# A change to a kernel

A Trainium2 kernel in raw Bass. Each change is traced through the code before it is run; then its result is given, and at the end why.

## The inputs

From the reference program:

~~~python
D_MODEL = 1024
BATCH = 1
SEQ = 1024
DEPTH = 1
DEC_BATCH = 8
DEC_SEQ = 16
PAST_LEN = 1024
CHUNK = 64
GMLP_CHUNK = 128
GMLP_WIDTH = D_MODEL // 2
GMLP_HEADS = 4
GMLP_HEAD_DIM = GMLP_WIDTH // GMLP_HEADS
SSM_WIDTH = D_MODEL - GMLP_WIDTH
SSM_GROUP = 16
SSM_GROUPS = SSM_WIDTH // SSM_GROUP
SSM_STATE = 64
MIX_WIDTH = GMLP_WIDTH + SSM_WIDTH
IN_WIDTH = 2 * GMLP_WIDTH + SSM_WIDTH
N_EXPERTS = 16
N_EXPERT_GROUPS = 4
EXPERTS_PER_GROUP = N_EXPERTS // N_EXPERT_GROUPS
TOP_K = 2
D_EXPERT = D_MODEL // 2
EPS = 1e-6
DT_MIN = 1e-3
DT_MAX = 1e-1
kernel_name = 'hybrid_gmlp_s5_moe_stream_step'
F32 = jnp.float32
~~~

The reference program's inputs, by name, type and shape:

~~~text
x_prompt: float32 [1, 1024, 1024]
x_sample: float32 [8, 16, 1024]
c_prompt: float32 [1, 1024]
c_sample: float32 [8, 1024]
state_s5_re: float32 [1, 8, 32, 64]
state_s5_im: float32 [1, 8, 32, 64]
w_ada: float32 [1, 1024, 6144]
b_ada: float32 [1, 6144]
g_norm_mix: float32 [1, 1024]
g_norm_ffn: float32 [1, 1024]
w_in: float32 [1, 1024, 1536]
gmlp_v_gain: float32 [1, 512]
gmlp_w_spatial: float32 [1, 4, 128, 128]
gmlp_b_spatial: float32 [1, 4, 128]
s5_a_re: float32 [1, 32, 64]
s5_a_im: float32 [1, 32, 64]
s5_log_dt: float32 [1, 32]
s5_b_re: float32 [1, 32, 64, 16]
s5_b_im: float32 [1, 32, 64, 16]
s5_c_re: float32 [1, 32, 16, 64]
s5_c_im: float32 [1, 32, 16, 64]
s5_d: float32 [1, 32, 16]
s5_w_glu: float32 [1, 512, 512]
s5_b_glu: float32 [1, 512]
w_out: float32 [1, 1024, 1024]
w_router: float32 [1024, 16]
b_router: float32 [16]
w_gate: float32 [1, 16, 1024, 512]
w_up: float32 [1, 16, 1024, 512]
w_down: float32 [1, 16, 512, 1024]
g_final: float32 [1024]
~~~

## The kernel

This version passes the check below. Parts that the changes do not touch are left out, as marked.

~~~python
import math
from contextlib import ExitStack
import concourse.bass as bass
from concourse import mybir
ALU = mybir.AluOpType
ACT = mybir.ActivationFunctionType
AX = mybir.AxisListType
F32 = mybir.dt.float32
I32 = mybir.dt.int32
BF16 = mybir.dt.bfloat16
F32R = mybir.dt.float32r
P = 128
D = 1024
KD = D // P
SEQ, DB, DS = 1024, 8, 16
NT = (SEQ + DB * DS) // P
TP = SEQ // P
TOK = NT * P
NC = 1 + DB
CG = 32
GW = D // 2
GH = 4
KG = GW // P
SG, SQ, SS = 32, 16, 64
PR = SG // 2
L = 8
CH = TOK // L
CP = SEQ // L
SB = 2
NE, NG, EG = 16, 4, 4
DE = D // 2
KE = DE // P
BN = 192
HB = BN // 2
REST = BN - P
CAP = TOK
ROUNDS = CAP // BN
EXTRA = 2 * TOK // (BN + 1)
MAXB = NE + EXTRA
SLOTS, SLW = 2 * KE + KE, D
EPS = 1e-6
PI = math.pi
TWO_PI_HI = 6.28125
TWO_PI_MID = 0.0019340515136718750
TWO_PI_LO = 2 * math.pi - TWO_PI_HI - TWO_PI_MID
assert CAP % BN == 0 and L * SQ == P and 2 * REST == P
def hybrid_step(nc, x_prompt, x_sample, c_prompt, c_sample, state_re, state_im, w_ada, b_ada, g_mix, g_ffn,
# ... lines 48 to 51 left out
    with ctx:
        def sb(name, shape, dt=F32):
            return ctx.enter_context(nc.sbuf_tensor(name, shape, dt))
        def sem(name):
            return ctx.enter_context(nc.semaphore(name))
        ctx.enter_context(nc.allow_non_contiguous_dma(reason="small parameter tables"))
        ub_d = nc.dram_tensor("ub_scratch", (GW, L, CH), F32).ap()
        y_d = nc.dram_tensor("y_scratch", (GW, L, CH), F32).ap()
        h2_d = nc.dram_tensor("h2_scratch", (TOK, D), F32).ap()
        list_d = nc.dram_tensor("list_scratch", (MAXB * BN, 1), I32).ap()
        ys_d = nc.dram_tensor("expert_rows", (MAXB * BN, D), F32).ap()
        sizes = dict(RA=9216, RB=4608, RC=4608, RD=2304, RE=4608, RF=4608, RG=4096, RT=2560, RW=12288)
        arena_at = -(-nc.sbuf_base // 32) * 32
        arena = sb("arena", [P, sum(sizes.values())])
# ... lines 66 to 70 left out
        def area(region, start, *shape, parts=P):
            n = math.prod(shape)
            a = off[region] + start
            flat = arena[0:parts, a:a + n]
            if len(shape) == 1:
                return flat
            names = ["i", "j", "k", "l"][:len(shape)]
            return flat.rearrange("p (" + " ".join(names) + ") -> p " + " ".join(names),
                                  **dict(zip(names[1:], shape[1:])))
        ring = area("RW", 0, 3, KD, 512)
        hT = area("RA", 0, KD, TOK)
        E = area("RW", 0, 2, PR, P)
        H = area("RD", 0, 2, 2, SB, CH)
# ... lines 84 to 90 left out
        U = area("RE", 0, SG, CH)
        yT = area("RA", 0, KG, L * CH)
        W = area("RF", 0, 2, PR, L + 1, SQ)
        X1 = area("RE", 0, NT, D)
        MT = area("RG", 0, SG, P)
# ... lines 96 to 116 left out
        KT = area("RE", 0, SG, P, parts=SQ)
# ... lines 118 to 127 left out
        XR = area("RB", 0, 2, D, parts=HB)
        OUT = area("RB", 2048, D)
        OUT_REST = area("RB", 3072, D, parts=REST)
# ... lines 131 to 134 left out
        def rounded(name, region, start, *shape, dt=F32R):
            return nc.alloc_sbuf_tensor_at(name, [P, *shape], dt, offset=arena_at + 4 * (off[region] + start))
# ... lines 137 to 153 left out
        WO_PIECES = [(0, 0), (0, 2), (0, 4), (0, 6), (1, 4), (1, 6), (1, 0), (1, 2)]
        SLICE_ORDER = [("gate", 0), ("up", 0), ("gate", 1), ("up", 1), ("gate", 2), ("up", 2), ("gate", 3), ("up", 3)] \
            + [("down", f) for f in range(KE)]
        YA = area("RW", 0, 4, 2, D)
# ... lines 158 to 173 left out
        LP = sb("LP", [P, 2, PR, L + 1])
        LR = sb("LR", [P, 2, PR, L])
# ... lines 176 to 201 left out
        b64 = area("RC", 2560, 32, parts=1)
        at_place = area("RT", 0, NT * BN).bitcast(BF16).rearrange("p (j n) -> p j n", n=BN)
        in_block = area("RG", D, 2 * NT, MAXB)
        num = area("RG", 2 * D, 2 * NT * MAXB).bitcast(BF16).rearrange("p (r j n) -> p r j n", r=2, n=MAXB)
        blk = area("RG", 3 * D, 2 * NT)
        list_i = area("RG", 3 * D + 64, BN, parts=MAXB).bitcast(I32)
        B = [ctx.enter_context(nc.psum_tensor(f"bank{i}", [P, 512], F32)) for i in range(6)]
        V = ctx.enter_context(nc.psum_tensor("bank67", [P, 2, 512], F32))
        B += [V[:, 0, :], V[:, 1, :]]
        names = ("setup_ps ada_used xr_v xr_s ld_x4 vn_mid diag_done comb_taken dt_wide route_dve route_pe ld_ws ys_zero idx_seen wide_in ws_zero ld_gain ld_vec ld_s5 ld_c ld_mlp ld_x0 ld_x1 ld_x2 ld_x3 ld_w0 "
                 "ld_w1 ld_w2 ld_xres consts zeroed cond_t cond_done w_table kt_ps kt_sb "
                 "kt_done mt_placed ada_rows ada_ps ada_sb am_done sq_done x_norm xt_ps ht_sb_v ht_sb_s "
                 "ub_ps ub_sb ub_out0 ub_out1 u_in v_ps v_gelu v_done v_out uu_ps u_sb e_done g_nat g_ps g_sb "
                 "v5_ps v5_used h_done ws_done mix_ps mix_sb y_ps y_sb y_out y_in glu_ps sig_sb b_done bc_ps "
                 "bc_sb wo_ps wo_used x1_done ss_done h2_rows h2_out0 h2_out1 h2t_ps h2t_sb lg_ps exp_done "
                 "wv_hi_done wv_lo_done hmh_done hml_done wo_hi_done wo_lo_done mh_done ml_done "
                 "place_done list_sb list_out tab_done idx_in rows_in xt2_ps xt2_sb gate_done "
                 "up_done he_full silu_done he_done w_used hi_done lo_done xh_done down_ps out_sb out_d rows_free "
                 "out_main rest_sb he_rest comb_in0 comb_in1 comb_in2 comb_in3 comb_used fin_ss fin_rs "
                 "fin_done y_done0 y_done1 y_done2 y_done3 fs_sb fs_out chain_v chain_s chain_g wdiag "
                 "dt_in mg_in stats_v std_v mod_all").split()
        S = {n: sem(n) for n in names}
        LDS = [sem(f"ld_slice{n}") for n in range(SLOTS)]
        block = ctx.enter_context(nc.Block())
        def chained(eng, s):
            count = [0]
            def link(ins):
                count[0] += 1
                ins.then_inc(s, 1)
                eng.wait_ge(s, count[0])
            return link
        def cols(w, c):
            return w.rearrange("(k p) n -> p k n", p=P)[:, :, c * 512:(c + 1) * 512]
        WSRC = {"ada": w_ada[0], "in": w_in[0], "glu": w_glu[0], "out": w_out[0]}
        SLOT_OF = {("ada", 0): 0, ("ada", 1): 1, ("ada", 2): 2, ("ada", 3): 0, ("in", 2): 1, ("in", 1): 2, ("in", 0): 1,
                   **{("ada", c): 2 for c in range(4, 12)}, ("glu", 0): 0, ("out", 0): 1, ("out", 1): 2}
        LDW = [S["ld_w0"], S["ld_w1"], S["ld_w2"]]
        LANDINGS = {item: 16 * [i for i in SLOT_OF if SLOT_OF[i] == slot].index(item) + 16 for item, slot in SLOT_OF.items()}
        def arrived(eng, item):
            eng.wait_ge(LDW[SLOT_OF[item]], LANDINGS[item])
            return ring[:, SLOT_OF[item]]
        U_OF_STEP = [(1,), (2, 3), (4,), (5,), (6,), (7, 8), (9,), (10, 11)]
        MIX_OF_STEP = [(), (), (0,), (1,), (2,), (), (3, 4), (5,)]
        IN_TURN = [("u", 0)] + [item for s in range(len(U_OF_STEP)) for item in
                                [("u", n) for n in U_OF_STEP[s]] + [("mix", t) for t in MIX_OF_STEP[s]]] + [("mix", t) for t in (6, 7, 8)]
        def turn_bank(item):
            return B[4 + IN_TURN.index(item) % 2]
        def bank_free(eng, item):
            at = IN_TURN.index(item)
            if at < 2:
                eng.wait_ge(S["v_gelu"], NT)
            else:
                kind, n = IN_TURN[at - 2]
                eng.wait_ge(S["u_sb" if kind == "u" else "mix_sb"], n + 1)
        def ada_bank(c):
            return B[4 + c % 2] if c < 4 else B[0]
        x_rows = x_prompt[0].rearrange("(t p) d -> t p d", p=P)
        xs_rows = x_sample.rearrange("b s d -> (b s) d")
        def x_tile(t):
            return x_rows[t] if t < TP else xs_rows
        def c_rows(eng, r, c_in):
            for h in range(2):
                for a_in in range(2):
                    src = c_in[0, 16 * h:16 * h + 16].rearrange("(gg a) q p -> a gg q p", a=2)[a_in]
                    eng.dma_start(crow[:, 2 * r + h, SS * a_in:SS * a_in + SS], src).then_inc(S["ld_c"], 16)
        @block.sync
        def _(sp):
            sp.dma_start(rows[0:8, 0], c_prompt.rearrange("a (k p) -> (a k) p", p=P)).then_inc(S["ld_vec"], 16)
            sp.dma_start(rows[8:72, 0], c_sample.rearrange("a (k p) -> (a k) p", p=P)).then_inc(S["ld_vec"], 16)
            sp.dma_start(rows[0:48, 1], b_ada.rearrange("a (k p) -> (a k) p", p=P)).then_inc(S["ld_mlp"], 16)
            sp.dma_start(rows[48:56, 1], g_mix.rearrange("a (k p) -> (a k) p", p=P)).then_inc(S["ld_mlp"], 16)
            sp.dma_start(rows[56:64, 1], g_ffn.rearrange("a (k p) -> (a k) p", p=P)).then_inc(S["ld_mlp"], 16)
            sp.dma_start(rows[64:68, 1], b_glu.rearrange("a (k p) -> (a k) p", p=P)).then_inc(S["ld_mlp"], 16)
            def load(kind, c, dst=None):
                slot = SLOT_OF[kind, c]
                sp.dma_start(ring[:, slot] if dst is None else dst, cols(WSRC[kind], c)).then_inc(LDW[slot], 16)
            load("ada", 0)
            load("ada", 1)
            load("ada", 2)
            sp.wait_ge(S["ada_used"], 1)
            load("ada", 3)
            sp.wait_ge(S["ada_used"], 2)
            load("in", 2)
            sp.wait_ge(S["ada_used"], 3)
            load("in", 1, wv_raw[:, :, :])
            sp.wait_ge(S["ub_ps"], 12)
# ... lines 288 to 290 left out
            for s in range(L):
                sp.dma_start(MT[SQ * s:SQ * s + SQ, :, SQ * s:P], KT[:, :, 0:P - SQ * s]).then_inc(S["mt_placed"], 16)
            sp.wait_ge(S["mt_placed"], 16 * L)
            sp.wait_ge(S["ub_out0"], 16 * KG // 2)
            sp.wait_ge(S["ub_out1"], 16 * KG // 2)
            for s in range(L):
                sp.dma_start(U[SQ * s:SQ * s + SQ], ub_d[:, s].rearrange("(g q) c -> q g c", q=SQ)).then_inc(S["u_in"], 16)
            sp.wait_ge(S["v_ps"], NT)
            load("ada", 4)
            def y_store(s):
                sp.wait_ge(S["y_sb"], s + 1)
                for pos in range(L):
                    sp.dma_start(y_d[64 * s:64 * s + 64, pos].rearrange("(g q) c -> q g c", q=SQ),
                                 U[SQ * pos:SQ * pos + SQ, 4 * s:4 * s + 4]).then_inc(S["y_out"], 16)
            def y_load(j):
                sp.dma_start(yT[:, j], y_d[P * j:P * j + P].rearrange("p s c -> p (s c)")).then_inc(S["y_in"], 16)
            for s in range(PR // SB):
                if s:
                    y_store(s - 1)
                if s < 7:
                    sp.wait_ge(S["ada_used"], 5 + s)
                    load("ada", 5 + s)
            sp.wait_ge(S["uu_ps"], 12)
            load("out", 0, wo_raw[0][:, :, :])
            sp.wait_ge(S["y_out"], 16 * L * 7)
            for j in range(KG - 1):
                y_load(j)
            y_store(7)
            load("glu", 0, ring[:, 0, 0:4])
            sp.wait_ge(S["y_out"], 16 * L * 8)
            y_load(KG - 1)
            sp.wait_ge(S["ada_used"], 12)
            load("out", 1, wo_raw[1][:, :, :])
            sp.dma_start(X1[:, 0:TP], x_prompt[0].rearrange("(t p) d -> p t d", p=P)).then_inc(S["ld_xres"], 16)
            sp.dma_start(X1[:, TP], xs_rows).then_inc(S["ld_xres"], 16)
            def slices(e, used):
                for n, (kind, f) in enumerate(SLICE_ORDER):
                    if used is not None:
                        sp.wait_ge(S["w_used"], used + n + 1)
                    if kind == "down":
                        sp.dma_start(w_raw[n], w_down[0, e].rearrange("a (f p) n -> p (a f) n", p=P)[:, f]).then_inc(LDS[n], 16)
                    else:
                        w = w_gate if kind == "gate" else w_up
                        src = w[0, e].rearrange("a (k p) n -> p (a k) n", p=P)[:, :, P * f:P * f + P]
                        sp.dma_start(w_raw[n].rearrange("p (k n) -> p k n", k=KD), src).then_inc(LDS[n], 16)
# ... lines 336 to 353 left out
        def _(gp):
# ... lines 355 to 360 left out
            g.memset(eps[:, :], EPS).then_inc(S["consts"], 1)
            gp.dma_start(arow[0:PR, 0], a_re[0].rearrange("(g a) p -> g (a p)", a=2)).then_inc(S["ld_s5"], 16)
            gp.dma_start(arow[0:PR, 1], a_im[0].rearrange("(g a) p -> g (a p)", a=2)).then_inc(S["ld_s5"], 16)
            gp.dma_start(dtnat[0:PR], log_dt[0].rearrange("(g a) -> g a", a=2)).then_inc(S["ld_s5"], 16)
            gp.dma_start(dqnat[0:SG], d_skip[0]).then_inc(S["ld_s5"], 16)
            for r, (s_in, b_in) in enumerate(((state_re, b_re), (state_im, b_im))):
                gp.dma_start(srow[:, r], s_in[0].rearrange("b (g a) p -> (b g) (a p)", a=2)).then_inc(S["ld_s5"], 16)
                gp.dma_start(bnat[:, r], b_in[0].rearrange("(g a) p q -> (a p) g q", a=2)).then_inc(S["ld_s5"], 16)
            c_rows(gp, 0, c_re)
            c_rows(gp, 1, c_im)
# ... lines 371 to 376 left out
            g.affine_select(out=tri[:, :], in_=tri[:, :], compare_op=ALU.is_gt, fill=0.0, base=0,
                            pattern=[[1, P]], channel_multiplier=-1).then_inc(S["consts"], 1)
            gp.wait_ge(S["ld_s5"], 16 * 8)
            g.tensor_copy(dtrow[0:PR], dtnat[0:PR].unsqueeze(2).to_broadcast([PR, 2, SS])).then_inc(S["dt_wide"], 1)
            g.memset(MT, 0.0).then_inc(S["zeroed"], 1)
            g.iota(ebase[:, :], pattern=[[BN, NE]], base=0, channel_multiplier=0, allow_small_or_imprecise_dtypes=True).then_inc(S["zeroed"], 1)
            g.iota(iot[:, :], pattern=[[1, EXTRA]], base=0, channel_multiplier=0, allow_small_or_imprecise_dtypes=True).then_inc(S["zeroed"], 1)
            g.iota(etab[:, :], pattern=[[1, NE]], base=0, channel_multiplier=0, allow_small_or_imprecise_dtypes=True).then_inc(S["zeroed"], 1)
            for dst, pattern, base, each in ((tok_low[:, :], [[0, 1]], 0, 1), (tok_high[:, :, :], [[0, 2], [P, NT]], 0, 0)):
                g.iota(dst, pattern=pattern, base=base, channel_multiplier=each, allow_small_or_imprecise_dtypes=True).then_inc(S["zeroed"], 1)
            gp.wait_ge(S["w_table"], 1)
            for s in range(PR // SB):
                sl = slice(SB * s, SB * s + SB)
                if s == 0:
                    gp.wait_ge(S["v_ps"], NT)
                else:
                    gp.wait_ge(S["g_ps"], s)
                for r in range(2):
                    lam0 = LR[:, 0, sl].unsqueeze(3).to_broadcast([P, SB, L, SQ])
                    lam1 = LR[:, 1, sl].unsqueeze(3).to_broadcast([P, SB, L, SQ])
                    b0 = bb[:, r, sl].unsqueeze(2).to_broadcast([P, SB, L, SQ])
                    b1 = bb[:, 1 - r, sl].unsqueeze(2).to_broadcast([P, SB, L, SQ])
                    t0, t1 = gtm[:, 0], gtm[:, 1]
                    lk(g.tensor_tensor(t0, lam0, b0, ALU.mult))
                    lk(g.tensor_tensor(t1, lam1, b1, ALU.mult))
                    last = g.tensor_tensor(gnat[:, r], t0, t1, ALU.subtract if r == 0 else ALU.add)
                    if r == 0:
                        lk(last)
                    else:
                        last.then_inc(S["g_nat"], 1)
                        gp.wait_ge(S["g_nat"], s + 1)
            gp.wait_ge(S["g_ps"], PR // SB)
            g.memset(wS, 0.0).then_inc(S["ws_zero"], 1)
            gp.wait_ge(S["mix_ps"], NT)
            gp.wait_ge(S["h_done"], PR // SB)
            gp.wait_ge(S["ld_xres"], 32)
            for dst, pattern, base in ((blocks, [[1, MAXB]], 0), (firsts, [[BN, MAXB]], BN), (places, [[1, BN]], 0)):
                g.iota(dst, pattern=pattern, base=base, channel_multiplier=0, allow_small_or_imprecise_dtypes=True).then_inc(S["zeroed"], 1)
            lk(g.memset(zf, 0.0))
            gp.dma_start(ys_d[NE * BN:MAXB * BN].rearrange("(p a) (b n) -> p (a b) n", p=64, n=256),
                         zf[0:64].unsqueeze(1).to_broadcast([64, EXTRA * BN // 64 * 4, 256])).then_inc(S["ys_zero"], 16)
            gp.wait_ge(S["list_out"], 16)
            gp.wait_ge(S["h2_out0"], 16 * 5)
            gp.wait_ge(S["h2_out1"], 16 * 4)
            def rows_of_block(first):
                gp.dma_start(idx[:, :], list_d[first].rearrange("(h p) a -> p (h a)", p=HB)).then_inc(S["idx_in"], 16)
            def gather_rows():
                for h in range(2):
                    gp.indirect_dma_start(out=XR[:, h], out_offset=None, in_=h2_d,
                                          in_offset=bass.IndirectOffsetOnAxis(ap=idx[:, h:h + 1], axis=0)).then_inc(S["rows_in"], 16)
# ... lines 427 to 432 left out
            with gp.Fori(1, n_blocks) as i:
# ... lines 434 to 436 left out
                gp.sem_inc(S["idx_seen"], 1)
                gather_rows()
                gp.wait_ge(S["rows_in"], 32 * i + 32)
            gp.wait_ge(S["ys_zero"], 16)
            gp.wait_ge(S["out_d"], 32 * n_blocks + 16)
            gp.sem_inc(S["idx_seen"], 1)
            gp.wait_ge(S["w_used"], SLOTS * n_blocks)
            gp.sem_inc(S["idx_seen"], 1)
            def gather_choices(t):
                if t >= 4:
                    gp.wait_ge(S["comb_used"], t - 3)
                for k in range(2):
                    gp.indirect_dma_start(out=YA[:, t % 4, k], out_offset=None, in_=ys_d,
                                          in_offset=bass.IndirectOffsetOnAxis(ap=lst[:, k, t:t + 1], axis=0)).then_inc(S[f"comb_in{t % 4}"], 16)
# ... lines 451 to 453 left out
        def _(act):
            a = nc.scalar
            lk = chained(act, S["chain_s"])
            for n in range(TP // 2):
                act.dma_start(x_pair[n], x_prompt[0].rearrange("(n t p) d -> n p t d", p=P, t=2)[n]).then_inc(S[f"ld_x{n}"], 16)
            act.dma_start(xin[TP], xs_rows).then_inc(S["ld_x4"], 16)
            act.dma_start(wsrow, w_sp[0].rearrange("h i j -> i h j")).then_inc(S["ld_ws"], 16)
            def x_sumsq(t):
                act.wait_ge(S[f"ld_x{t // 2}"], 16)
                lk(a.activation(junk_x, xin[t], ACT.Square, accum_out=st[:, 0, t:t + 1]))
                a.activation(st[:, 1, t:t + 1], st[:, 0, t:t + 1], ACT.Sqrt, scale=1.0 / D, bias=eps[:, 0:1]).then_inc(S["sq_done"], 1)
            def x_columns(t):
                act.wait_ge(S["xt_ps"], t + 1)
                a.copy(hT[:, 4:8, P * t:P * t + P], B[2 * (t % 2) + 1][:, :].rearrange("p (k m) -> p k m", k=4)).then_inc(S["xr_s"], 1)
            def modulation_rows(c):
                act.wait_ge(S["ada_used"], c + 1)
                if c:
                    act.wait_ge(S["ada_ps"], c)
                a.copy(arows, ada_bank(c)[:, :]).then_inc(S["ada_rows"], 1)
            act.wait_ge(S["setup_ps"], 1)
            a.activation(cT[:, :, 0:NC].rearrange("p k j -> p j k"), B[5][:, 128:200].rearrange("p (j k) -> p j k", k=KD), ACT.Silu).then_inc(S["cond_done"], 1)
            act.wait_ge(S["consts"], 1)
            x_sumsq(0)
            x_sumsq(1)
            act.wait_ge(S["setup_ps"], 2)
            a.copy(vecT[:, :], B[6][:, 0:68]).then_inc(S["cond_done"], 1)
            x_columns(0)
# ... lines 481 to 483 left out
            x_sumsq(3)
            act.wait_ge(S["setup_ps"], 3)
            a.copy(q[:, 0], B[7][:, 32:48]).then_inc(S["dt_in"], 1)
            a.copy(aT[:, :, :], B[7][:, 0:32].rearrange("p (r g) -> p r g", r=2)).then_inc(S["cond_t"], 1)
            a.copy(h0[:, :, :, :], B[7][:, 128:384].rearrange("p (r b g) -> p r b g", r=2, b=DB)).then_inc(S["cond_t"], 1)
            a.copy(cc, B[6][:, :].rearrange("p (r g q) -> p r g q", r=2, g=PR)).then_inc(S["cond_t"], 1)
            a.copy(dq[:, :], B[7][0:SQ, 48:48 + SG]).then_inc(S["cond_t"], 1)
            act.wait_ge(S["dt_in"], 1)
            a.activation(q[:, 1], q[:, 0], ACT.Exp).then_inc(S["dt_in"], 1)
            act.wait_ge(S["mg_in"], 1)
            a.activation(q[:, 4], q[:, 2], ACT.Exp).then_inc(S["dt_in"], 1)
            a.activation(q[:, 5], q[:, 2], ACT.Exp, scale=float(L)).then_inc(S["dt_in"], 1)
            x_columns(2)
            x_columns(3)
            x_sumsq(4)
            x_sumsq(5)
            act.wait_ge(S["mg_in"], 2)
            a.activation(q[:, 8], q[:, 6], ACT.Sin).then_inc(S["dt_in"], 1)
            a.activation(q[:, 9], q[:, 7], ACT.Sin).then_inc(S["dt_in"], 1)
            x_columns(4)
            x_columns(5)
# ... lines 505 to 510 left out
            x_columns(8)
            act.wait_ge(S["setup_ps"], 4)
            a.copy(wT[:, :, :], B[2][:, :].rearrange("p (h i) -> p h i", h=GH)).then_inc(S["ws_done"], 1)
            modulation_rows(2)
            modulation_rows(3)
            act.wait_ge(S["am_done"], 1)
            for at, n in ((0, 384), (384, 384), (768, 256)):
                for k in range(4, KD):
                    last = a.activation(hT[:, k, at:at + n], hT[:, k, at:at + n], ACT.Identity, scale=Am[:, k, 0:1], bias=modT[:, k, 0:1])
                last.then_inc(S["ht_sb_s"], 1)
            def v_weights_high(k):
                a.copy(wv_hi[:, k], wv_raw[:, k]).then_inc(S["wv_hi_done"], 1)
            def v_columns_high(t):
                if t >= 2:
                    act.wait_ge(S["v_ps"], t - 1)
                a.copy(hm_hi[:, t % 2], hT[:, :, P * t:P * t + P]).then_inc(S["hmh_done"], 1)
            for n in range(12):
# ... lines 528 to 541 left out
                if n == 6:
                    act.dma_start(wr[:, :, :], w_router.rearrange("(k p) n -> p k n", p=P)).then_inc(S["ld_ws"], 16)
                    act.dma_start(brt[:, :], b_router.partition_broadcast(P)).then_inc(S["ld_ws"], 16)
            act.wait_ge(S["ht_sb_v"], 4)
            act.wait_ge(S["e_done"], 1)
# ... lines 547 to 553 left out
            act.wait_ge(S["kt_done"], 1)
            act.dma_start(vgain, v_gain[0].partition_broadcast(P)).then_inc(S["ld_gain"], 16)
            act.dma_start(bsp, b_sp[0].partition_broadcast(P)).then_inc(S["ld_gain"], 16)
            for t in range(NT):
                act.wait_ge(S["v_ps"], t + 1)
                if t + 2 < NT:
                    v_columns_high(t + 2)
                a.activation(vn[:, t], B[4 + (12 + t) % 4][:, :], ACT.Gelu_apprx_tanh).then_inc(S["v_gelu"], 1)
            act.wait_ge(S["stats_v"], NT)
            a.activation(st[:, 2], st[:, 3], ACT.Sqrt, bias=eps[:, 0:1]).then_inc(S["std_v"], 1)
            def u_gelu(n):
                tb, j = divmod(n, KG)
                act.wait_ge(S["uu_ps"], n + 1)
                a.activation(uT[:, j, 384 * tb:384 * tb + 384], turn_bank(("u", n))[:, 0:384], ACT.Gelu_apprx_tanh).then_inc(S["u_sb"], 1)
            def g_columns(s):
                act.wait_ge(S["g_ps"], s + 1)
                if s:
                    act.wait_ge(S["v5_ps"], s)
                a.copy(gt, B[2][:, :].rearrange("p (r g m) -> p r g m", r=2, g=SB)).then_inc(S["g_sb"], 1)
            def y_gelu(s):
                act.wait_ge(S["y_ps"], s + 1)
                for o in range(2):
                    last = a.activation(U[:, 4 * s + o:4 * s + 4:2], B[1 + 2 * o][:, 0:SB * CH].rearrange("p (g c) -> p g c", g=SB),
                                        ACT.Gelu_apprx_tanh)
                last.then_inc(S["y_sb"], 1)
            act.wait_ge(S["stats_v"], NT + 1)
            for t in range(NT):
                a.activation(vn[:, t], vn[:, t], ACT.Identity, scale=st[:, 5, t:t + 1], bias=st[:, 3, t:t + 1]).then_inc(S["vn_mid"], 1)
            u_gelu(0)
            g_columns(0)
            for s in range(PR // SB):
# ... lines 585 to 591 left out
                if s + 1 < PR // SB:
                    g_columns(s + 1)
            act.wait_ge(S["ws_zero"], 1)
            act.wait_ge(S["ws_done"], 2)
            for b in range(DB):
                act.dma_start(wS[DS * b:DS * b + DS, :, DS * b:DS * b + DS], wT[0:DS, :, 0:DS]).then_inc(S["wdiag"], 16)
            y_gelu(7)
            act.wait_ge(S["setup_ps"], 5)
            a.copy(fsr, B[2][:, :].rearrange("p (r m) -> p r m", r=4)).then_inc(S["fs_sb"], 1)
            act.wait_ge(S["fs_sb"], 1)
            for r, (o_p, o_s) in enumerate(((sp_re, ss_re), (sp_im, ss_im))):
                act.dma_start(o_s[0].rearrange("b (g a) p -> (b g) (a p)", a=2), fsr[:, r]).then_inc(S["fs_out"], 16)
                act.dma_start(o_p[0, 0].rearrange("(g a) p -> g (a p)", a=2), fsr[0:PR, 2 + r]).then_inc(S["fs_out"], 16)
            act.wait_ge(S["v_done"], 1)
            act.dma_start(v_new[0].rearrange("b s d -> (b s) d"), vn[:, NT - 1]).then_inc(S["v_out"], 16)
            act.wait_ge(S["mix_ps"], NT)
            act.wait_ge(S["mod_all"], 1)
            def widen(dst, src, first):
                a.copy(dst.rearrange("p (k b s) -> p k b s", k=KD, b=DB),
                       src[:, first:first + KD, 1:NC].unsqueeze(3).to_broadcast([P, KD, DB, DS])).then_inc(S["wide_in"], 1)
            for n, (src, first) in ((1, (Af, 0)), (3, (modT, 24)), (5, (modT, 16))):
                widen(bc[:, n], src, first)
            for n in range(6):
                act.wait_ge(S["bc_ps"], n + 1)
                for h in range(2):
                    last = a.copy(bc[:, n, 512 * h:512 * h + 512], B[2 * (n % 2) + h][:, :])
                last.then_inc(S["bc_sb"], 1)
            def wo_high(piece):
                h, k = WO_PIECES[piece]
                a.copy(wo_hi[h][:, k:k + 2], wo_raw[h][:, k:k + 2]).then_inc(S["wo_hi_done"], 1)
            def m_high(t):
                if t >= 2:
                    act.wait_ge(S["wo_ps"], 2 * t - 2)
                a.copy(m_hi[:, t % 2, 0:KG], uT[:, :, P * t:P * t + P])
                a.copy(m_hi[:, t % 2, KG:KD], bT[:, :, P * t:P * t + P]).then_inc(S["mh_done"], 1)
# ... lines 627 to 643 left out
            def h2_columns(t):
                act.wait_ge(S["h2t_ps"], t + 1)
                if t >= 2:
                    act.wait_ge(S["lg_ps"], t - 1)
                for h in range(2):
                    last = a.copy(h2T[:, t % 2, 4 * h:4 * h + 4], B[h][:, :].rearrange("p (k m) -> p k m", k=4))
                last.then_inc(S["h2t_sb"], 1)
                act.dma_start(h2_d[P * t:P * t + P], h2r[:, t % 2]).then_inc(S[f"h2_out{t % 2}"], 16)
# ... lines 652 to 661 left out
            widen(gfb[:, 1], modT, 40)
            act.dma_start(gfin, g_final.partition_broadcast(P)).then_inc(S["ld_gain"], 16)
            act.wait_ge(S["route_dve"], 1)
            a.activation(rt[:, 1], rt[:, 0], ACT.Exp).then_inc(S["exp_done"], 1)
            for n in range(6, 8):
# ... lines 667 to 670 left out
            def high_parts(i, *slots):
                for n in slots:
                    act.wait_ge(LDS[n], 16 * i + 16)
                    a.copy(w_hi[n], w_raw[n]).then_inc(S["hi_done"], 1)
# ... lines 675 to 680 left out
            def rows_to_columns(i, h):
                act.wait_ge(S["xt2_ps"], 2 * i + h + 1)
                for m in range(2):
                    last = a.copy(x_hl[:, 4 * m:4 * m + 4, 0, HB * h:HB * h + HB],
                                  B[2 * h + m][:, 0:4 * HB].rearrange("p (k n) -> p k n", k=4))
                last.then_inc(S["xh_done"], 1)
# ... lines 687 to 731 left out
        def _(pe):
            T = nc.tensor
# ... lines 734 to 736 left out
            def modulation(c):
                w = arrived(pe, ("ada", c))
                if c >= 2:
                    pe.wait_ge(S["ada_sb"], c - 1 if c < 4 else c)
                for k in range(KD):
                    j = k % (P // CG)
                    last = T.matmul(ada_bank(c)[CG * j:CG * j + CG, :], cT[:, k], w[:, k], start=(k == j), stop=(k != j))
                last.then_inc(S["ada_used"], 1)
            def modulation_turned(c):
                pe.wait_ge(S["ada_rows"], c + 1)
                for j in range(4):
                    last = T.matmul(ada_bank(c)[:, NC * j:NC * j + NC], arows[:, P * j:P * j + P], sel[:, :], start=True, stop=True)
                last.then_inc(S["ada_ps"], 1)
            def turned(x, t, banks):
                for k in range(KD):
                    last = T.transpose(B[banks + k // 4][:, P * (k % 4):P * (k % 4) + P], x[:, P * k:P * k + P], ident[:, :])
                return last
            def x_turned(t):
                pe.wait_ge(S["x_norm"], t + 1)
                if t >= 2:
                    pe.wait_ge(S["xr_v"], t - 1)
                    pe.wait_ge(S["xr_s"], t - 1)
                turned(xin[t], t, 2 * (t % 2)).then_inc(S["xt_ps"], 1)
# ... lines 760 to 838 left out
            def u_columns(n):
                tb, j = divmod(n, KG)
                bank_free(pe, ("u", n))
                for k in range(KD):
                    last = T.matmul(turn_bank(("u", n))[:, 0:384], w_u[:, k, P * j:P * j + P], hT[:, k, 384 * tb:384 * tb + 384],
                                    start=(k == 0), stop=(k == KD - 1))
                last.then_inc(S["uu_ps"], 1)
            def mix(t):
                pe.wait_ge(S["u_sb"], 4 * (t // 3) + 4)
                bank_free(pe, ("mix", t))
                if t == 0:
                    pe.wait_ge(S["v_done"], 1)
                    pe.wait_ge(S["ws_done"], 2)
                if t == TP:
                    pe.wait_ge(S["wdiag"], 16 * DB)
                for h in range(GH):
                    last = T.matmul(turn_bank(("mix", t))[:, P * h:P * h + P], vn[:, t, P * h:P * h + P], (wT if t < TP else wS)[:, h],
                                    start=True, stop=True)
                last.then_inc(S["mix_ps"], 1)
            def g_turned(s):
                pe.wait_ge(S["g_nat"], s + 1)
                if s:
                    pe.wait_ge(S["g_sb"], s)
                for r in range(2):
                    for i in range(SB):
                        last = T.transpose(B[2][:, P * (SB * r + i):P * (SB * r + i) + P],
                                           gnat[:, r, i].rearrange("p l q -> p (l q)"), ident[:, :])
                last.then_inc(S["g_ps"], 1)
            def chunk_inputs(s):
                pe.wait_ge(S["g_sb"], s + 1)
                if s:
                    pe.wait_ge(S["v5_used"], s)
                for r in range(2):
                    for i in range(SB):
                        for lo in (0, SS):
                            last = T.matmul(V[lo:lo + SS, r, CH * i:CH * i + CH], gt[:, r, i, lo:lo + SS],
                                            U[:, 2 * (SB * s + i) + lo // SS], start=True, stop=True)
                last.then_inc(S["v5_ps"], 1)
            def outputs(s):
                pe.wait_ge(S["h_done"], s + 1)
                if s:
                    pe.wait_ge(S["y_sb"], s)
                for i in range(SB):
                    gp = SB * s + i
# ... lines 883 to 908 left out
            for t in (6, 7, 8):
                mix(t)
            pe.wait_ge(S["g_sb"], PR // SB)
            for r in range(2):
                T.transpose(B[2][:, P * r:P * r + P], fs[:, r, 1:NC].rearrange("p b g -> p (b g)"), ident[:, :])
            for r in range(2):
                last = T.transpose(B[2][0:PR, P * (2 + r):P * (2 + r) + P], fs[:, r, 0], ident[:, :])
            last.then_inc(S["setup_ps"], 1)
            pe.wait_ge(S["mix_sb"], NT)
            pe.wait_ge(S["mod_all"], 1)
            def spread(n, src, first, own, banks=0):
                if n >= 2:
                    pe.wait_ge(S["bc_sb"], min(n - 1, 6))
                if n % 2:
                    pe.wait_ge(S["wide_in"], n // 2 + 1)
                for k in range(KD):
                    col = src[:, first + k]
                    wide = col[:, 0:1].to_broadcast([P, P]) if n % 2 == 0 else own[:, P * k:P * k + P]
                    last = T.transpose(B[banks + 2 * (n % 2) + k // 4][:, P * (k % 4):P * (k % 4) + P], wide, ident[:, :])
                last.then_inc(S["bc_ps"], 1)
# ... lines 929 to 931 left out
            w = arrived(pe, ("glu", 0))
            pe.wait_ge(S["y_sb"], 8)
            pe.wait_ge(S["y_in"], 16 * KG)
            for n in range(16):
# ... lines 936 to 944 left out
            def h2_turn(t):
                pe.wait_ge(S["h2_rows"], t + 1)
                if t:
                    pe.wait_ge(S["h2t_sb"], t)
                turned(h2r[:, t % 2], t, 0).then_inc(S["h2t_ps"], 1)
            def router(t):
                pe.wait_ge(S["h2t_sb"], t + 1)
                if t == 0:
                    pe.wait_ge(S["ld_ws"], 16 * 3)
                for k in range(KD):
                    last = T.matmul(B[2][:, NE * t:NE * t + NE], h2T[:, t % 2, k], wr[:, k], start=(k == 0), stop=(k == KD - 1))
                last.then_inc(S["lg_ps"], 1)
# ... lines 957 to 981 left out
            pe.wait_ge(S["consts"], 3)
            pe.wait_ge(S["route_dve"], 2)
            oh = ohb[:, :, :].rearrange("p t e -> p (t e)")
            T.matmul(B[3][:, 0:NT * NE], tri[:, :], oh, start=True, stop=False)
            for d in range(1, NT):
                T.matmul(B[3][:, NE * d:NT * NE], ones[:, :], oh[:, 0:(NT - d) * NE], start=False, stop=(d == NT - 1))
            for t in range(NT):
                last = T.matmul(B[2][:, 256:256 + NE], ones[:, :], oh[:, NE * t:NE * t + NE], start=(t == 0), stop=(t == NT - 1))
            last.then_inc(S["route_pe"], 1)
            pe.wait_ge(S["route_dve"], 3)
            for c in range(2 * NT):
                if c % 3 == 0:
                    pe.wait_ge(S["place_done"], c // 3 + 1)
                for r in range(2):
                    last = T.matmul(B[0][0:MAXB, 0:BN], num[:, r, c], at_place[:, c], start=(c == 0 and r == 0), stop=(c == 2 * NT - 1 and r == 1))
            last.then_inc(S["route_pe"], 1)
            pe.wait_ge(S["list_sb"], 1)
            pe.wait_ge(S["bc_sb"], 8)
# ... lines 1000 to 1002 left out
            def turn_rows(i):
                pe.wait_ge(S["rows_in"], 32 * i + 32)
                for h in range(2):
                    for k in range(KD):
                        last = T.transpose(B[2 * h + k // 4][:, HB * (k % 4):HB * (k % 4) + HB], XR[:, h, P * k:P * k + P],
                                           ident[0:HB, 0:HB])
                    last.then_inc(S["xt2_ps"], 1)
# ... lines 1010 to 1012 left out
            def products(o, w_h, w_l, k, first, last):
                T.matmul(o[:, 0:2 * BN], w_h, x_hl[:, k].rearrange("p r n -> p (r n)"), start=first, stop=False)
                return T.matmul(o[:, 0:BN], w_l, x_hl[:, k, 0], start=False, stop=last)
            def block_on_pe(i, more):
                pe.wait_ge(S["xt2_sb"], 2 * i + 2)
                for f in range(KE):
                    for m, (bank, name) in enumerate(((f % 2, "gate_ps"), (2 + f % 2, "up_ps"))):
                        n = 2 * f + m
                        pe.wait_ge(S["lo_done"], SLOTS * i + n + 1)
                        if m == 0:
                            pe.wait_ge(S["he_done"], KE * i + (f if f >= 2 else 1))
                        for k in range(KD):
                            last = products(B[bank], w_hi[n][:, P * k:P * k + P], w_lo[n][:, P * k:P * k + P], k, k == 0, k == KD - 1)
# ... lines 1026 to 1069 left out
        def _(dve):
            v = nc.vector
            lk = chained(dve, S["chain_v"])
            def tt(o, a, b, op):
                return v.tensor_tensor(o, a, b, op)
            def cmul(o, x, y, t):
                lk(tt(t[0], x[0], y[0], ALU.mult))
                lk(tt(t[1], x[1], y[1], ALU.mult))
                lk(tt(o[0], t[0], t[1], ALU.subtract))
                lk(tt(t[0], x[0], y[1], ALU.mult))
                lk(tt(t[1], x[1], y[0], ALU.mult))
                lk(tt(o[1], t[0], t[1], ALU.add))
            def modulation(c):
                dve.wait_ge(S["ada_ps"], c + 1)
                tt(modT[:, 4 * c:4 * c + 4], ada_bank(c)[:, 0:4 * NC].rearrange("p (j c) -> p j c", j=4),
                   vecT[:, 4 * c:4 * c + 4].unsqueeze(2).to_broadcast([P, 4, NC]), ALU.add).then_inc(S["ada_sb"], 1)
            def x_normalised(t):
                dve.wait_ge(S["sq_done"], t + 1)
                lk(v.reciprocal(st[:, 4, t:t + 1], st[:, 1, t:t + 1]))
                v.tensor_scalar(xin[t], xin[t], st[:, 4, t:t + 1], None, ALU.mult).then_inc(S["x_norm"], 1)
            def x_columns(t):
                dve.wait_ge(S["xt_ps"], t + 1)
                v.tensor_copy(hT[:, 0:4, P * t:P * t + P], B[2 * (t % 2)][:, :].rearrange("p (k m) -> p k m", k=4)).then_inc(S["xr_v"], 1)
# ... lines 1093 to 1109 left out
            def wrap(x):
                for op, lim, add in ((ALU.is_gt, PI, -2 * PI), (ALU.is_lt, -PI, 2 * PI)):
                    lk(v.tensor_scalar(q[:, 10], x, lim, add, op, ALU.mult))
                    lk(tt(x, x, q[:, 10], ALU.add))
# ... lines 1114 to 1117 left out
            v.tensor_scalar(q[:, 6], q[:, 3], 3.1415925, -3.1415925, ALU.min, ALU.max).then_inc(S["mg_in"], 1)
# ... lines 1119 to 1149 left out
            def square(c, s, t0, t1):
                lk(tt(t0, c, c, ALU.mult))
                lk(tt(t1, s, s, ALU.mult))
                lk(v.scalar_tensor_tensor(out=s, in0=s, scalar=2.0, in1=c, op0=ALU.mult, op1=ALU.mult))
                lk(tt(c, t0, t1, ALU.subtract))
                lk(tt(t0, c, c, ALU.mult))
                lk(tt(t1, s, s, ALU.mult))
                lk(tt(t0, t0, t1, ALU.add))
                lk(v.tensor_scalar(t0, t0, -0.5, 1.5, ALU.mult, ALU.add))
                lk(tt(c, c, t0, ALU.mult))
                lk(tt(s, s, t0, ALU.mult))
# ... lines 1161 to 1207 left out
            v.scalar_tensor_tensor(out=W[:, 1], in0=wtmp, scalar=-1.0, in1=wtmp2, op0=ALU.mult,
                                   op1=ALU.subtract).then_inc(S["w_table"], 1)
            dve.wait_ge(S["ada_used"], 4)
            lk(v.memset(E[:, 0, :, 0], 1.0))
            lk(v.memset(E[:, 1, :, 0], 0.0))
# ... lines 1213 to 1221 left out
            def v_columns_low(t):
                dve.wait_ge(S["hmh_done"], t + 1)
                tt(hm_lo[:, t % 2], hT[:, :, P * t:P * t + P], hm_hi[:, t % 2], ALU.subtract).then_inc(S["hml_done"], 1)
# ... lines 1225 to 1232 left out
            for t in range(NT):
# ... lines 1234 to 1237 left out
                lk(v.bn_aggr(mv[:, t], bn6[:, t % 2]))
                v.tensor_copy(st[:, 3, t:t + 1], mv[:, t, 1:2]).then_inc(S["stats_v"], 1)
            dve.wait_ge(S["std_v"], 1)
            dve.wait_ge(S["ld_gain"], 32)
            lk(v.reciprocal(st[:, 5], st[:, 2]))
            v.scalar_tensor_tensor(out=st[:, 3], in0=mv[:, :, 0], scalar=-1.0, in1=st[:, 5], op0=ALU.mult,
                                   op1=ALU.mult).then_inc(S["stats_v"], 1)
            for t in range(NT):
                dve.wait_ge(S["vn_mid"], t + 1)
                last = tt(vn[:, t], vn[:, t], vgain, ALU.mult)
            last.then_inc(S["v_done"], 1)
            def mixed(t):
                dve.wait_ge(S["mix_ps"], t + 1)
                src = turn_bank(("mix", t))[:, :]
                if t < TP:
                    lk(tt(src.rearrange("p (h i) -> p h i", h=GH), src.rearrange("p (h i) -> p h i", h=GH), bsp, ALU.add))
                else:
                    for h in range(GH):
                        rows_h = src[:, P * h:P * h + P].rearrange("p (b s) -> p b s", b=DB)
                        lk(tt(rows_h, rows_h, bsp[:, h, 0:DS].unsqueeze(1).to_broadcast([P, DB, DS]), ALU.add))
                tt(uT[:, :, P * t:P * t + P], uT[:, :, P * t:P * t + P], src.rearrange("p (h i) -> p h i", h=GH),
                   ALU.mult).then_inc(S["mix_sb"], 1)
# ... lines 1260 to 1263 left out
            for s in range(PR // SB):
# ... lines 1265 to 1299 left out
                lk(v.tensor_copy(h[:, :, :, CP:CH:2], hs))
                v.tensor_copy(h[:, :, :, CP + 1:CH:2], mid).then_inc(S["h_done"], 1)
                dve.wait_ge(S["h_done"], s + 1)
                for t in MIX_OF_STEP[s]:
                    mixed(t)
            modulation(11)
            dve.wait_ge(S["ada_sb"], 12)
            v.scalar_tensor_tensor(out=Af[:, :, :], in0=modT[:, 32:40], scalar=1.0,
                                   in1=vecT[:, 56:64].unsqueeze(2).to_broadcast([P, KD, NC]),
                                   op0=ALU.add, op1=ALU.mult).then_inc(S["mod_all"], 1)
            for t in (6, 7, 8):
                mixed(t)
            def wo_low(piece):
                h, k = WO_PIECES[piece]
                dve.wait_ge(S["wo_hi_done"], piece + 1)
                tt(wo_lo[h][:, k:k + 2], wo_raw[h][:, k:k + 2], wo_hi[h][:, k:k + 2], ALU.subtract).then_inc(S["wo_lo_done"], 1)
            def m_low(t):
                dve.wait_ge(S["mh_done"], t + 1)
                sl = slice(P * t, P * t + P)
                tt(u_lo[:, :, sl], uT[:, :, sl], m_hi[:, t % 2, 0:KG], ALU.subtract)
                tt(b_lo[:, :, sl], bT[:, :, sl], m_hi[:, t % 2, KG:KD], ALU.subtract).then_inc(S["ml_done"], 1)
# ... lines 1321 to 1357 left out
            def low_parts(i, *slots):
                for n in slots:
                    dve.wait_ge(S["hi_done"], SLOTS * i + n + 1)
                    tt(w_lo[n], w_raw[n], w_hi[n], ALU.subtract).then_inc(S["lo_done"], 1)
# ... lines 1362 to 1370 left out
            lk(v.tensor_reduce(col(0), r3[0], AX.X, ALU.max))
            tt(r3[0], r3[0], spread(col(0)), ALU.subtract).then_inc(S["route_dve"], 1)
            dve.wait_ge(S["exp_done"], 1)
            lk(v.tensor_reduce(col(1), r3[1], AX.X, ALU.add))
            lk(v.reciprocal(col(1), col(1)))
            lk(tt(r3[1], r3[1], spread(col(1)), ALU.mult))
            def rank(o, x, t, w):
                for i in range(4):
                    lk(v.memset(o[:, :, i], float(i)))
                for d in (1, 2, 3):
                    lk(tt(t[:, :, 0:4 - d], x[:, :, d:4], x[:, :, 0:4 - d], ALU.is_gt))
                    lk(tt(o[:, :, 0:4 - d], o[:, :, 0:4 - d], t[:, :, 0:4 - d], ALU.add))
                    lk(tt(o[:, :, d:4], o[:, :, d:4], t[:, :, 0:4 - d], ALU.subtract))
# ... lines 1384 to 1395 left out
            for n in (6, 7):
                lk(tt(r4[n], r4[n], gsel, ALU.mult))
            tt(ohb[:, :, :], r3[6], r3[7], ALU.add).then_inc(S["route_dve"], 1)
            dve.wait_ge(S["zeroed"], 9)
            dve.wait_ge(S["route_pe"], 1)
            cnt = B[2][:, 256:256 + NE]
            nb, cum, shift = rt[:, 10, 0:NE], rt[:, 11, 0:NE], rt[:, 12, 0:NE]
# ... lines 1403 to 1459 left out
            def both_halves(o, bank):
                return v.tensor_reduce(o, bank[:, 0:2 * BN].rearrange("p (r n) -> p n r", r=2), AX.X, ALU.add)
            def columns_low(i, h):
                dve.wait_ge(S["xh_done"], 2 * i + h + 1)
                for m in range(2):
                    sl = slice(HB * h, HB * h + HB)
                    last = tt(x_hl[:, 4 * m:4 * m + 4, 1, sl], B[2 * h + m][:, 0:4 * HB].rearrange("p (k n) -> p k n", k=4),
                              x_hl[:, 4 * m:4 * m + 4, 0, sl], ALU.subtract)
                last.then_inc(S["xt2_sb"], 1)
# ... lines 1469 to 1506 left out
            def combined(t):
                dve.wait_ge(S["comb_used"], t + 1)
                for h in range(2):
                    sl = slice(512 * h, 512 * h + 512)
                    last = tt(comb[:, t % 2, sl], B[2 * (t % 4) + h][:, :], gfb[:, 0 if t < TP else 1, sl], ALU.mult)
                last.then_inc(S["comb_taken"], 1)
                dve.wait_ge(S["comb_taken"], t + 1)
                tt(X1[:, t], X1[:, t], comb[:, t % 2], ALU.add).then_inc(S["fin_ss"], 1)
            def finished(t):
                dve.wait_ge(S["fin_rs"], t + 1)
                lk(v.reciprocal(st[:, 4, t:t + 1], st[:, 1, t:t + 1]))
                if t >= 4:
                    dve.wait_ge(S[f"y_done{t % 4}"], 16 * (t // 4))
                v.scalar_tensor_tensor(out=fin[:, t % 4], in0=X1[:, t], scalar=st[:, 4, t:t + 1], in1=gfin,
                                       op0=ALU.mult, op1=ALU.mult).then_inc(S["fin_done"], 1)
# ... lines 1522 to 1526 left out
_INS = ['x_prompt', 'x_sample', 'c_prompt', 'c_sample', 'state_s5_re', 'state_s5_im', 'w_ada', 'b_ada', 'g_norm_mix',
# ... lines 1528 to 1530 left out
_OUTS = [(1, SEQ, D), (DB, DS, D), (1, 1, SG, SS), (1, 1, SG, SS), (1, DB, SG, SS), (1, DB, SG, SS), (1, DB, DS, GW)]
def kernel(**inputs):
# ... lines 1533 to 1538 left out
    for name in _INS:
        a = _np.ascontiguousarray(inputs[name])
        arrays[f"in_{name}_dram"] = a
        args.append(nc.dram_tensor(f"in_{name}_dram", a.shape, _mybir.dt.from_np(a.dtype), kind="ExternalInput").ap())
    for i, shape in enumerate(_OUTS):
        args.append(nc.dram_tensor(f"out_{i}_dram", shape, _mybir.dt.float32, kind="ExternalOutput").ap())
# ... lines 1545 to 1548 left out
~~~

## The check

Each version is built for the chip and then run in the instruction-level simulator with its race detector on. The run must end, and the outputs must be finite and agree with the reference within bounds. A version can fail by a data race, a semaphore race, a deadlock, NaN or inf, wrong values, a read of memory that it has not written, or a refusal by the build. The simulator fills memory that was never written with NaN and refuses most reads of bytes that still belong to an earlier tile.

## Change 1, to the kernel above

~~~diff
--- before.py
+++ after.py
@@ -208,7 +208,7 @@
         B = [ctx.enter_context(nc.psum_tensor(f"bank{i}", [P, 512], F32)) for i in range(6)]
         V = ctx.enter_context(nc.psum_tensor("bank67", [P, 2, 512], F32))
         B += [V[:, 0, :], V[:, 1, :]]
-        names = ("setup_ps ada_used xr_v xr_s ld_x4 vn_mid diag_done comb_taken dt_wide route_dve route_pe ld_ws ys_zero idx_seen wide_in ws_zero ld_gain ld_vec ld_s5 ld_c ld_mlp ld_x0 ld_x1 ld_x2 ld_x3 ld_w0 "
+        names = ("y_last setup_ps ada_used xr_v xr_s ld_x4 vn_mid diag_done comb_taken dt_wide route_dve route_pe ld_ws ys_zero idx_seen wide_in ws_zero ld_gain ld_vec ld_s5 ld_c ld_mlp ld_x0 ld_x1 ld_x2 ld_x3 ld_w0 "
                  "ld_w1 ld_w2 ld_xres consts zeroed cond_t cond_done w_table kt_ps kt_sb "
                  "kt_done mt_placed ada_rows ada_ps ada_sb am_done sq_done x_norm xt_ps ht_sb_v ht_sb_s "
                  "ub_ps ub_sb ub_out0 ub_out1 u_in v_ps v_gelu v_done v_out uu_ps u_sb e_done g_nat g_ps g_sb "
@@ -219,7 +219,7 @@
                  "up_done he_full silu_done he_done w_used hi_done lo_done xh_done down_ps out_sb out_d rows_free "
                  "out_main rest_sb he_rest comb_in0 comb_in1 comb_in2 comb_in3 comb_used fin_ss fin_rs "
                  "fin_done y_done0 y_done1 y_done2 y_done3 fs_sb fs_out chain_v chain_s chain_g wdiag "
-                 "dt_in mg_in stats_v std_v mod_all").split()
+                 "dt_in mg_in stats_v std_v ").split()
         S = {n: sem(n) for n in names}
         LDS = [sem(f"ld_slice{n}") for n in range(SLOTS)]
         block = ctx.enter_context(nc.Block())
@@ -297,16 +297,9 @@
                 sp.dma_start(U[SQ * s:SQ * s + SQ], ub_d[:, s].rearrange("(g q) c -> q g c", q=SQ)).then_inc(S["u_in"], 16)
             sp.wait_ge(S["v_ps"], NT)
             load("ada", 4)
-            def y_store(s):
-                sp.wait_ge(S["y_sb"], s + 1)
-                for pos in range(L):
-                    sp.dma_start(y_d[64 * s:64 * s + 64, pos].rearrange("(g q) c -> q g c", q=SQ),
-                                 U[SQ * pos:SQ * pos + SQ, 4 * s:4 * s + 4]).then_inc(S["y_out"], 16)
             def y_load(j):
                 sp.dma_start(yT[:, j], y_d[P * j:P * j + P].rearrange("p s c -> p (s c)")).then_inc(S["y_in"], 16)
             for s in range(PR // SB):
-                if s:
-                    y_store(s - 1)
                 if s < 7:
                     sp.wait_ge(S["ada_used"], 5 + s)
                     load("ada", 5 + s)
@@ -315,9 +308,8 @@
             sp.wait_ge(S["y_out"], 16 * L * 7)
             for j in range(KG - 1):
                 y_load(j)
-            y_store(7)
             load("glu", 0, ring[:, 0, 0:4])
-            sp.wait_ge(S["y_out"], 16 * L * 8)
+            sp.wait_ge(S["y_last"], 16 * L)
             y_load(KG - 1)
             sp.wait_ge(S["ada_used"], 12)
             load("out", 1, wo_raw[1][:, :, :])
@@ -384,6 +376,11 @@
             g.iota(etab[:, :], pattern=[[1, NE]], base=0, channel_multiplier=0, allow_small_or_imprecise_dtypes=True).then_inc(S["zeroed"], 1)
             for dst, pattern, base, each in ((tok_low[:, :], [[0, 1]], 0, 1), (tok_high[:, :, :], [[0, 2], [P, NT]], 0, 0)):
                 g.iota(dst, pattern=pattern, base=base, channel_multiplier=each, allow_small_or_imprecise_dtypes=True).then_inc(S["zeroed"], 1)
+            def y_store(s):
+                gp.wait_ge(S["y_sb"], s + 1)
+                for pos in range(L):
+                    gp.dma_start(y_d[64 * s:64 * s + 64, pos].rearrange("(g q) c -> q g c", q=SQ),
+                                 U[SQ * pos:SQ * pos + SQ, 4 * s:4 * s + 4]).then_inc(S["y_out" if s < 7 else "y_last"], 16)
             gp.wait_ge(S["w_table"], 1)
             for s in range(PR // SB):
                 sl = slice(SB * s, SB * s + SB)
@@ -405,8 +402,12 @@
                     else:
                         last.then_inc(S["g_nat"], 1)
                         gp.wait_ge(S["g_nat"], s + 1)
+                if s >= 2:
+                    y_store(s - 2)
             gp.wait_ge(S["g_ps"], PR // SB)
             g.memset(wS, 0.0).then_inc(S["ws_zero"], 1)
+            y_store(6)
+            y_store(7)
             gp.wait_ge(S["mix_ps"], NT)
             gp.wait_ge(S["h_done"], PR // SB)
             gp.wait_ge(S["ld_xres"], 32)
@@ -605,7 +606,7 @@
             act.wait_ge(S["v_done"], 1)
             act.dma_start(v_new[0].rearrange("b s d -> (b s) d"), vn[:, NT - 1]).then_inc(S["v_out"], 16)
             act.wait_ge(S["mix_ps"], NT)
-            act.wait_ge(S["mod_all"], 1)
+            act.wait_ge(S["am_done"], 2)
             def widen(dst, src, first):
                 a.copy(dst.rearrange("p (k b s) -> p k b s", k=KD, b=DB),
                        src[:, first:first + KD, 1:NC].unsqueeze(3).to_broadcast([P, KD, DB, DS])).then_inc(S["wide_in"], 1)
@@ -915,7 +916,7 @@
                 last = T.transpose(B[2][0:PR, P * (2 + r):P * (2 + r) + P], fs[:, r, 0], ident[:, :])
             last.then_inc(S["setup_ps"], 1)
             pe.wait_ge(S["mix_sb"], NT)
-            pe.wait_ge(S["mod_all"], 1)
+            pe.wait_ge(S["am_done"], 2)
             def spread(n, src, first, own, banks=0):
                 if n >= 2:
                     pe.wait_ge(S["bc_sb"], min(n - 1, 6))
@@ -1306,7 +1307,7 @@
             dve.wait_ge(S["ada_sb"], 12)
             v.scalar_tensor_tensor(out=Af[:, :, :], in0=modT[:, 32:40], scalar=1.0,
                                    in1=vecT[:, 56:64].unsqueeze(2).to_broadcast([P, KD, NC]),
-                                   op0=ALU.add, op1=ALU.mult).then_inc(S["mod_all"], 1)
+                                   op0=ALU.add, op1=ALU.mult).then_inc(S["am_done"], 1)
             for t in (6, 7, 8):
                 mixed(t)
             def wo_low(piece):
~~~

### Trace

1. The hunks in order:
 - `names` gains `y_last`.
 - `names` loses `mod_all`, so the semaphore count is unchanged.
 - Sync: `y_store` is removed, both from the eight-step loop and before `load("glu", 0, ring[:, 0, 0:4])`. The wait `y_out >= 16*L*8` becomes `y_last >= 16*L`.
 - Gpsimd: `y_store` is defined there. It reads `U`, writes `y_d`, and increments `y_out` for s < 7 and `y_last` for s = 7.
 - Gpsimd: calls are `y_store(s - 2)` for s >= 2, then `y_store(6)` and `y_store(7)` after the `wS` memset.
 - Scalar and PE: `mod_all >= 1` becomes `am_done >= 2`.
 - Vector: the `Af` instruction increments `am_done`.

2. Counts of `y_out`. Each `y_store` issues L = 8 DMAs of 16, which is 128. Stores 0..6 give 896, and sync waits `16 * L * 7` = 896. The wait needs the full total, so no partial completion can meet it. Store 7 gives 128 on `y_last`, and sync waits 128. Splitting the names keeps store 7 from filling the 896 count. Each wait equals everything that was issued on its semaphore up to that point, which is the form the Trainium skill's DMA page asks for. Both counts close.

3. Data through `y_d`. Store s covers rows 64s..64s+63. `y_load(0..2)` reads rows 0..383, which are stores 0..5, covered by 896. `y_load(3)` reads rows 384..511, stores 6 and 7. Those are covered by 896 plus `y_last` at 128. The DRAM path is ordered by completion counts even though the issuing queue is now gpsimd.

4. Source `U`. The store waits `y_sb >= s + 1`, and `y_gelu(s)` puts that increment on its last activation. `U[:, 4s:4s+4]` is therefore written before store s reads it. `X1` later overwrites RE and RF (9216 columns across 4608 + 4608). That load follows `y_last >= 128`, so store 7 has landed, and `y_sb` 8 means `outputs(7)` has finished with U and W. No conflict is found here.

5. Does gpsimd now block itself in a cycle?
 - Trip s = 2: `g_nat` reaches 3, then `y_store(0)` waits `y_sb >= 1`. That needs `outputs(0)`, hence `h_done` 1 and `v5_ps` 1, hence `g_sb` 1, which needs `g_nat` 1.
 - Trip s = 5: `g_nat` is 6, and the wait is `y_sb >= 4`, needing `outputs(3)` and `g_nat` 4.
 - Trip s = 7: `g_nat` is 8, and the wait is `y_sb >= 6`.
 - A cycle would need PE to place `g_turned(s + 1)` ahead of `outputs(s - 2)`, or ACT to place the matching `g_columns` ahead. The printed ACT loop ends each trip with `g_columns(s + 1)`. The PE loop order is left out. Two stages of slack are visible, and no cycle is shown.

6. After the loop gpsimd waits `g_ps >= 8`, clears `wS`, and only then does `y_store(6)` and `y_store(7)`. `ws_zero` is incremented before those waits, and ACT waits `ws_zero` before `y_gelu(7)`. Putting the stores after the memset avoids a cycle there. `y_store(7)` waits `y_sb` 8, reached by `y_gelu(7)` after the `wdiag` DMAs are issued. This closes.

7. `am_done`. ACT waits 1 before `hT` is scaled, and the second increment is on `Af` after `modulation(11)`. The earlier increment line is left out. `Af` follows `ada_sb` 12, far behind the first use. If the first increment is a single one, value 2 can only be reached by `Af`. The printed waits of 1 fit that. No fault is shown.

8. Waits that left with the removed sync calls. The old sync program waited `y_sb >= s` at each trip, `y_sb >= 7` before `load("out", 0)`, and `y_sb >= 8` before `load("glu", 0, ...)`. The ada loads keep `ada_used`, and slot 2 is released by its PE reader. `wo_raw[0]` has its region left out. It still has `uu_ps >= 12`, and nothing further can be settled for it.

9. `load("glu", 0, ring[:, 0, 0:4])` writes RW columns 0..4*512-1 = 0..2047. Which other buffer lies there? `E = area("RW", 0, 2, PR, P)` has 2*16*128 = 4096 columns from RW 0. `E[:, 0]` is columns 0..2047, exactly the destination. E is set up after `ada_used >= 4`, when slot 0 is free. Slot 0 gets no further load until glu, so E holds its place through the S5 phase.

10. Who reads E, and until when? The E setup follows `square(c, s, t0, t1)`, which doubles and renormalises a cosine and sine pair. E starts with `E[:, 0, :, 0]` = 1 and `E[:, 1, :, 0]` = 0, so it is a table of rotations for 128 chunks (CP = 128) of 16 group pairs. The per-step vector work producing `H` and `h_done` is the natural reader, at pairs 2s and 2s+1. For s = 7 that is `E[:, 0, 14:16]`, columns 1792..2047. Those lines (1265 to 1299) are left out, so the reader is inferred from the table's shape and lifetime.

11. Does anything still order step 7 on vector before the glu DMA? Before it, sync has:
 - `ada_used >= 11`: `modulation(10)` on PE, needing `ada_sb` 10, which is not `h_done` 8.
 - `uu_ps >= 12`: `u_columns(11)` sits two places after `("mix", 4)`, so it needs `mix_sb` 5. `mixed(4)` belongs to step 6, after `h_done` 7.
 - `y_out >= 896`: `y_store(6)`, whose waits are `g_ps` 8 and `y_sb` 7. `y_gelu(6)` needs `y_ps` 7, and `outputs(6)` waits `h_done >= 7`.
 None of these reaches `h_done` 8. The old wait `y_sb >= 8` did, through `outputs(7)` with its `pe.wait_ge(S["h_done"], s + 1)`.

12. Could queue order on gpsimd or sync supply it? Store 7 is issued by gpsimd, and sync waits `y_last` only after the glu load. The `y_load` calls ahead carry no wait of their own. The Trainium skill's DMA page says that only completion semaphores order transfers, and that engines run unsynchronised. So the glu write may overlap vector's last step.

13. Remaining place: `load("out", 1)` and the X1 loads stay behind `y_last`. They keep the old strength.

14. Weighing. Counts, DRAM ordering and gpsimd progress hold as far as printed. The fault expected first is the write of glu weights over `E[:, 0]`, with only seven steps of `y_sb` behind it, while vector's step 7 may still read E. The forecast is a data race on SBUF. The uncertainty is that the E reads are in left-out lines.

Verdict before the run: it fails with a data race (chance of passing: 23 in 100).

### Result

The version failed with a data race.

~~~text
RaceCondition: Single-core race (core 0)
WRITE(arena) without proper synchronization with prior op READ(arena) which is DVE instruction #535, but this WRITE is only synchronized with DVE instructions through #516. The current op is SDMA packets on HWDGE queue of SP (qSPDynamicHW) engines 0,1,2,3,4,5,6,7,8,9,10,11,12,13,14,15 (#41 on engine 0).
Prior Instruction I-5202 : DVE TensorTensor wait:S[chain_v]>=430 out=[dt.float32@arena_set+19584:[[48896, 128], [1, 512]]] in=[dt.float32@arena_set+38400:[[48896, 128], [0, 2], [1, 256]], dt.float32@arena_set+20096:[[48896, 128], [1, 512]]] op=AluOpType.mult  update:S[chain_v]++1
Current Instruction I-165 :  SP DMACopy out=[dt.float32@arena_set+36608:[[48896, 128], [512, 4], [1, 512]]] in=[dt.float32@in_s5_w_glu_dram_set:[[512, 128], [65536, 4], [1, 512]]] queue=qSPDynamicHW mode=Copy oob_is_err=True cce_op=AluOpType.bypass single_packet=False ant_dge_precooked=True  update:S[ld_w0]+=16
~~~

## Trying a fix

Steps 9 to 11 found this. The write at 36608 is the glu load at the start of RW. DVE #535 reads from 38400, which is `E[:, 0, 14:16]`; SP is synchronised only through #516. Restoring `y_sb >= 8` before the load supplies `h_done` 8 through `outputs(7)`.

~~~diff
--- before.py
+++ after.py
@@ -309,4 +309,5 @@
             for j in range(KG - 1):
                 y_load(j)
+            sp.wait_ge(S["y_sb"], 8)
             load("glu", 0, ring[:, 0, 0:4])
             sp.wait_ge(S["y_last"], 16 * L)
~~~

`y_gelu(7)` follows `outputs(7)`, which waits `h_done` 8, so every step's reads of E end before the glu write, as in the passing version. Eight is the full count of `y_sb`. Its producers need no later SP load, so a deadlock is unlikely. The remaining risk is an overwrite hidden in left-out lines, such as the region of `wo_raw[0]`, whose load lost its `y_sb` wait, or another use of `am_done`. That risk looks smaller than the chance of a pass. Chance of passing: 81 in 100.

The patched version passed the check.

The run confirms that `sp.wait_ge(S["y_sb"], 8)` removes the reported race and that no deadlock or second fault shows in the simulator; the patched version was not run on a chip. The patch cures the fault and keeps the stores on gpsimd. It orders slightly more than the reported race needs, since the glu load also waits for `outputs(7)` and `y_gelu(7)`, beyond vector's step 7; the kernel before the change had that order too. That the forecast's E reads all end by `h_done` 8 rests on left-out lines.

## Why change 1 failed

Before the change, sync ran `y_store(7)` just ahead of `load("glu", 0, ring[:, 0, 0:4])`. Its `sp.wait_ge(S["y_sb"], s + 1)` guarded the store's source and, by program order, the glu write as well.

The deciding rule is from the code and the Trainium skill's overview of the architecture: engines run unsynchronised, and only a semaphore orders a DMA against another engine's read. On a chip, glu weights could replace E mid-step and spoil what vector's step 7 computes from it; not run.

The trace in hindsight. Steps 9 to 11 decided it, and they hold. One count in step 11, recounted from `IN_TURN`: `("u", 11)` stands at turn 16 and `("mix", 4)` at turn 14, so the need for `mix_sb` 5 is right. Step 12 draws the right conclusion but credits the DMA page with saying that engines run unsynchronised; that statement is in the overview.

Step 10 inferred the reader from left-out lines; the message confirms it. Step 5 (PE order), step 7 (first `am_done` increment) and step 8 (region of `wo_raw[0]`) also rested on left-out lines. The patched version passes with those parts unchanged, so no fault from them shows in the simulator.

To carry over. When a store is moved to another engine's queue, list what its wait also ordered for whatever the old queue issues later. Check the bytes that each such DMA writes or reads against every view sharing them, and see that a remaining wait still orders it against each conflicting use.
